# A change to a kernel

A Trainium2 kernel in Tile. Each change is traced through the code before it is run; then its result is given, and at the end why.

## The inputs

From the reference program:

~~~python
D_MODEL = 2048
BATCH = 1
SEQ = 256
DEPTH = 2
DEC_BATCH = 8
DEC_SEQ = 8
PAST_LEN = 2048
PAGE_SIZE = 128
S5_WIDTH = D_MODEL // 2
S5_GROUP = 16
S5_GROUPS = S5_WIDTH // S5_GROUP
S5_STATE = 64
LRU_WIDTH = D_MODEL // 2
LRU_BLOCKS = 8
LRU_BLOCK = LRU_WIDTH // LRU_BLOCKS
CONV_WIDTH = 4
LRU_C = 8.0
RET_HEADS = 8
RET_DK = 128
RET_DV = 128
RET_WIDTH = RET_HEADS * RET_DV
RET_CHUNK = 128
ROPE_BASE = 10000.0
NORM_EPS = 1e-6
GN_EPS = 1e-5
IN_SIZES = (S5_WIDTH, S5_WIDTH, LRU_WIDTH, LRU_WIDTH, RET_HEADS * RET_DK, RET_HEADS * RET_DK,
            RET_WIDTH, RET_WIDTH, D_MODEL, D_MODEL, D_MODEL)
N_IN = sum(IN_SIZES)
kernel_name = 'hybrid_s5_rglru_retention_step'
~~~

The reference program's inputs, by name, type and shape:

~~~text
x_prompt: float32 [1, 256, 2048]
x_sample: float32 [8, 8, 2048]
state_s5_re: float32 [2, 8, 64, 64]
state_s5_im: float32 [2, 8, 64, 64]
state_lru: float32 [2, 8, 1024]
state_conv: float32 [2, 8, 3, 1024]
state_ret: float32 [2, 8, 8, 128, 128]
norm_g: float32 [2, 2048]
w_in: float32 [2, 2048, 14336]
s5_lambda_re: float32 [2, 64, 64]
s5_lambda_im: float32 [2, 64, 64]
s5_log_dt: float32 [2, 64]
s5_b_re: float32 [2, 64, 64, 16]
s5_b_im: float32 [2, 64, 64, 16]
s5_c_re: float32 [2, 64, 16, 64]
s5_c_im: float32 [2, 64, 16, 64]
s5_d: float32 [2, 1024]
s5_w_glu: float32 [2, 1024, 1024]
s5_b_glu: float32 [2, 1024]
lru_conv_w: float32 [2, 4, 1024]
lru_conv_b: float32 [2, 1024]
lru_w_a: float32 [2, 8, 128, 128]
lru_b_a: float32 [2, 1024]
lru_w_x: float32 [2, 8, 128, 128]
lru_b_x: float32 [2, 1024]
lru_lambda: float32 [2, 1024]
ret_gn_g: float32 [2, 1024]
w_branch_s5: float32 [2, 1024, 2048]
w_branch_lru: float32 [2, 1024, 2048]
w_branch_ret: float32 [2, 1024, 2048]
w_out: float32 [2, 2048, 2048]
final_norm_g: float32 [2048]
~~~

## The kernel

This version passes the check below. Parts that the changes do not touch are left out, as marked.

~~~python
import math
from contextlib import ExitStack
import numpy as np
import concourse.bass as bass
import concourse.bacc as bacc
import concourse.tile as tile
from concourse import mybir
from concourse.bass_utils import run_bass_kernel_spmd
F32 = mybir.dt.float32
F32R = mybir.dt.float32r
I32 = mybir.dt.int32
AF = mybir.ActivationFunctionType
OP = mybir.AluOpType
PSUM = bass.MemoryType.PSUM
DRAM = bass.MemoryType.DRAM
DEPTH, D, W = 2, 2048, 1024
SEQ, NB, NS, PAST = 256, 8, 8, 2048
# ... lines 18 to 27 stand in the diff
PV = dict(norm=0, s5d=16, bglu=24, convw=32, convb=64, ba=72, bx=80, lam=88, gn=96, fin=104)
NPV = 120
INPUTS = ['x_prompt', 'x_sample', 'state_s5_re', 'state_s5_im', 'state_lru', 'state_conv', 'state_ret',
# ... lines 31 to 34 left out
OUTPUTS = [('y_prompt', (1, SEQ, D)), ('y_sample', (NB, NS, D)),
# ... lines 36 to 39 left out
K_ZP, K_ZS, K_GP, K_G2, K_MC, K_MB, K_VM = 0, 16, 24, 56, 88, 90, 92
NK = 100
def shape_constants():
    f = np.float32
    half = DK // 2
# ... lines 45 to 49 left out
    lg = np.log1p(-np.exp2(-5.0 - np.arange(HEADS)))
# ... lines 51 to 54 left out
    sm = np.zeros((128, NK))
# ... lines 56 to 58 left out
    for h in range(HEADS):
# ... lines 60 to 66 left out
        for s in range(4):
            v = 1.0 if s < 2 else g
            sm[:, K_GP + 4 * h + s] = v
            sm[:, K_G2 + 4 * h + s] = v * v
    for t in range(2):
        sm[:, K_MC + t] = ((p // 16) % 2 == t)
        sm[:, K_MB + t] = (p // 64 == t)
# ... lines 74 to 88 stand in the diff
    def add(self, o, a, b):
        self.tt(o, a, b, OP.add)
# ... lines 91 to 118 stand in the diff
        return self.pvv.tile(shape, dt, name=name, tag="v")
    def rt(self, shape, dt=F32, name="rt"):
        return self.pr.tile(shape, dt, name=name, tag="r")
    def ps(self, name="ps"):
        return self.pside.tile([128, 512], F32, name=name, tag="s")
# ... lines 124 to 141 left out
    def rsqrt_vec(self, out, v, t):
        self.ts(out.bitcast(I32), v.bitcast(I32), 1, OP.logical_shift_right)
        self.ts(out.bitcast(I32), out.bitcast(I32), -1.0, OP.mult, 1597463007.0, OP.add)
        for _ in range(3):
            self.mul(t, out, out)
            self.stt(t, t, -0.5, v, OP.mult, OP.mult)
            self.stt(out, t, 1.5, out, OP.add, OP.mult)
    def constants(self):
        nc, I = self.nc, self.I
# ... lines 151 to 172 stand in the diff
        self.ts(t, p[:, :NPV], 1.0, OP.mult)
        self.pv[l] = t
    def pcol(self, l, key, i):
        c = PV[key] + i
        return self.pv[l][:, c:c + 1]
    def norm_begin(self):
        self.acc = self.vt([128, T], name="acc")
        self.nacc = 0
    def norm_feed(self, k, x32, g):
        xh = self.pxg.tile([128, T], F32R, name="xh", tag=f"xh{k}")
        xl = self.pxg.tile([128, T], F32R, name="xl", tag=f"xl{k}")
        self.copy(xh, x32, scale=g)
        self.stt(xl, x32, g, xh.bitcast(F32), OP.mult, OP.subtract)
        self.xh[k], self.xl[k] = xh, xl
        self.sumsq(x32)
    def sumsq(self, x32):
        if self.nacc == 0:
            self.act(self.acc, x32, AF.Square)
        else:
            sq = self.vt([128, T], name="sq")
# ... lines 193 to 195 left out
    def norm_end(self):
        yield
        p = self.ps()
        self.nc.tensor.matmul(p[:, :T], self.ones, self.acc, start=True, stop=True)
        v = self.vt([128, T])
        t = self.vt([128, T])
        self.ts(v, p[:, :T], 1.0 / D, OP.mult, EPS, OP.add)
        self.rstd = self.pl.tile([128, T], F32, name="rstd", tag="rstd")
# ... lines 204 to 240 stand in the diff
        nxt = [0]
        def col(n=1):
# ... lines 243 to 252 stand in the diff
            b = self.wt([128, 32, 16], name="s5b")
            nc.sync.dma_start(b, I[nm][l].rearrange("(q g) p c -> (g p) q c", g=2))
            B.append(b)
# ... lines 256 to 297 left out
        lamr = self.pl.tile([128, 32], F32, name="lamr", tag="lamr")
        lami = self.pl.tile([128, 32, 2], F32, name="lami", tag="lami")
# ... lines 300 to 302 left out
        self.lamr, self.lami = lamr, lami
        nr, ni = col(), lami[:, :, 1]
        self.ts(nr, lamr, -1.0, OP.add)
        den, t2, cre, cim = col(), col(), col(), col()
# ... lines 307 to 312 left out
        self.add(cre, cre, t2)
        self.mul(cre, cre, den)
        yield
        self.mul(cim, ni, lr0)
# ... lines 317 to 334 stand in the diff
        ct = self.pct.tile([128, 2, 32, 32], F32, name="ct", tag="ct")
        self.ct = ct
        for i, nm in enumerate(('s5_c_re', 's5_c_im')):
# ... lines 338 to 420 stand in the diff
        t2 = self.pcs.tile(sh, F32, name="cs2", tag="cs2")
        g.tensor_tensor(t1, old, lr, op=OP.mult)
        g.tensor_tensor(t2, self.swap(old), li, op=OP.mult)
        g.tensor_tensor(t1, t1, new, op=OP.add)
        g.tensor_tensor(new, t1, t2, op=OP.add)
    def swap(self, a):
        ap = [list(d) for d in a.ap]
        off = a.offset + ap[2][0]
# ... lines 429 to 521 stand in the diff
        self.GH = self.ph.tile([128, 2, 8, T], F32R, name="GH", tag="H")
        for j in range(4):
            self.spawn(self.s5_gelu_pair(j))
# ... lines 525 to 535 left out
        self.act(q, q, AF.Sigmoid, scale=2.0 * math.sqrt(2.0 / math.pi))
# ... lines 537 to 551 left out
    def lru_setup(self, l):
        nc, I = self.nc, self.I
        t = self.pl.tile([128, 20, 8], F32, name="lt", tag="lt")
        lam = self.pv[l][:, PV['lam']:PV['lam'] + 8]
        cs = [t[:, i] for i in range(20)]
        na, e, s, z, q = cs[5:10]
        self.ts(na, lam, -1.0, OP.mult)
        self.tt(na, na, lam, OP.min)
        yield from self.exp_vec(e, na, cs[0:5])
        self.ts(s, e, 2.0, OP.add)
        nc.vector.reciprocal(s, s)
        self.mul(s, s, e)
        self.mul(z, s, s)
        self.ts(q, z, 1.0 / 17, OP.mult)
        for k in (15, 13, 11, 9, 7, 5, 3):
            self.stt(q, q, 1.0 / k, z, OP.add, OP.mult)
        yield
        self.stt(q, q, 1.0, s, OP.add, OP.mult)
# ... lines 570 to 576 stand in the diff
        self.lst = self.pl.tile([128, 8, 36], F32, name="lst", tag="lst")
        yield 2
        p = self.ps()
        for k in range(8):
            nc.tensor.transpose(p[:, k * 32:(k + 1) * 32], r[:, k * 128:(k + 1) * 128], self.ident[:32, :32])
        yield
        self.lin = self.pl.tile([128, 8, 32], F32, name="lin", tag="lin")
        self.copy(self.lin.rearrange("p k r -> p (k r)"), p[:, :256])
# ... lines 585 to 593 stand in the diff
        for n in range(2):
            self.mul(us[:, n, :, 3:], pt[:, n, SEQ:T].rearrange("p (b s) -> p b s", s=NS),
                     self.rstd[:, SEQ:].rearrange("p (b s) -> p b s", s=NS))
# ... lines 597 to 602 left out
        for n in range(2):
            while self.lbusy >= 2:
# ... lines 605 to 610 stand in the diff
                self.stt(xc, u[:, n, k:k + CONVW], self.pcol(l, 'convw', 8 * k + b), xc, OP.mult, OP.add)
            self.copy(self.lst[:, b, 9:12], u[:, n, SEQ:SEQ + 3])
            self.copy(self.lst[:, b, 12:36].rearrange("p (b k) -> p b k", k=3), us[:, n, :, 8:11])
            self.spawn(self.lru_blk(l, b, xc, wg[:, :, n]))
            yield
# ... lines 616 to 649 stand in the diff
        self.copy(self.lst[:, b, 1:9], h[:, S0 + 7:S0 + 85:11])
        while not self.flag.get(('zl', l, j)):
# ... lines 652 to 667 left out
    def lru_out(self, l):
        nc, O = self.nc, self.O
        yield
        o = self.rt([36, W], name="lo")
        for half in range(2):
# ... lines 673 to 682 left out
    def silu_z(self, l, store, key, j, pt):
# ... lines 684 to 691 left out
        self.flag[key, l, j] = True
# ... lines 693 to 699 left out
    def ret_qk(self, l, m, which, pt):
        nc = self.nc
        raw = self.wt([128, 2, T], name="rraw")
# ... lines 703 to 721 left out
        self.ret[which, m] = a
        self.flag[which, l, m] = True
# ... lines 724 to 728 left out
        vt = self.wt([128, 2, 2, 128], name="rvt")
# ... lines 730 to 741 left out
        nc, I, O, sm = self.nc, self.I, self.O, self.sm
# ... lines 743 to 785 left out
        vt, vs = self.ret.pop(('v', m))
        po = []
# ... lines 788 to 812 left out
        v, rs, t = (vv[:, i] for i in range(3))
# ... lines 814 to 820 left out
        on = []
# ... lines 822 to 869 left out
        self.sg[j] = g
        return
        yield
    def merge(self, br, j, pt):
        g = self.sg.pop(j)
        if br == 0:
            if j % 2 == 0:
                self.mg[j // 2] = self.pmg.tile([128, 4, T], F32, name="mg", tag="mg")
# ... lines 878 to 890 left out
    def out_proj(self, l, j, pt):
        nc = self.nc
        xo = self.xo.pop(j)
# ... lines 894 to 909 left out
        self.ytok[j] = yt
# ... lines 911 to 921 left out
        self.xo[j] = x
    def finish(self):
        nc, O = self.nc, self.O
# ... lines 925 to 930 left out
        v, rs, t = (vv[:, i] for i in range(3))
# ... lines 932 to 945 left out
    def blocks(self):
        I = self.I
        for l in range(DEPTH):
# ... lines 949 to 952 left out
            def yb(kind, k):
                return self.yhl[k // 2][:, kind, k % 2]
            def inp(col, fn, *a):
# ... lines 956 to 967 stand in the diff
                yield ('call', lambda l=l, m=m: self.spawn(self.ret_heads(l, m)), ())
                yield inp(C_Q + 256 * m, self.ret_qk, l, m, 'q')
                yield inp(C_K + 256 * m, self.ret_qk, l, m, 'k')
                yield inp(C_V + 256 * m, self.ret_v, l, m)
                yield inp(C_ZR + 256 * m, self.silu_z, l, self.szr, 'zr', m)
            for j in range(4):
                yield inp(C_Z5 + 256 * j, self.silu_z, l, self.sz5, 'z5', j)
            yield ('call', lambda l=l: self.spawn(self.s5_gelu(l)), ())
            yield from self.merge_blocks(l, 1, inp, wb['ret'], yb, C_GR)
# ... lines 977 to 982 stand in the diff
                yield ('call', self.x_prefetch, (l, j))
                yield (w_out[:, 256 * j:256 * j + 256], 16, lambda kind, k: self.M[:, kind, k],
                       self.out_proj, (l, j))
    def merge_blocks(self, l, br, inp, wb, yb, cg):
# ... lines 987 to 989 left out
        for j in range(1, 8):
            yield inp(cg + 256 * j, self.gate, j)
            yield br_blk(j - 1)
        yield br_blk(7)
# ... lines 994 to 1007 stand in the diff
        for b in self.blocks():
            if b[0] == 'call':
                calls.setdefault(nblk, []).append(b[1:])
                continue
# ... lines 1012 to 1018 stand in the diff
                t = self.praw.tile([128, 4, 256], F32, name="raw", tag="raw")
                nc.sync.dma_start(t, b[0][c * 512:(c + 1) * 512, :].rearrange("(k p) n -> p k n", p=128))
                raw[i] = t
        def prep(u):
            i, h = divmod(u, 2)
            if i < len(chunks):
                hi = self.phl.tile([128, 2, 256], F32R, name="whi", tag="whi")
                lo = self.phl.tile([128, 2, 256], F32R, name="wlo", tag="wlo")
                self.split(hi, lo, raw[i][:, 2 * h:2 * h + 2])
# ... lines 1028 to 1049 stand in the diff
                for n in range(2):
                    for kk in range(2):
                        k = 4 * c + 2 * h + kk
                        xh, xl = b[2](0, k), b[2](1, k)
                        o = pt[:, n, :T]
                        cs = slice(n * 128, (n + 1) * 128)
# ... lines 1056 to 1068 stand in the diff
    def build(self):
        tc = self.tc
        with ExitStack() as st:
            def pool(name, bufs, **k):
                return st.enter_context(tc.tile_pool(name=name, bufs=bufs, **k))
# ... lines 1074 to 1077 left out
            self.pxg = pool("pxg", 1)
            self.ph = pool("ph", 1)
            self.pmg = pool("pmg", 4)
# ... lines 1081 to 1087 stand in the diff
            self.pside = pool("pside", 4, space=PSUM)
# ... lines 1089 to 1099 stand in the diff
    arrays = {n: np.ascontiguousarray(inputs[n]) for n in INPUTS}
    arrays.update(consts)
    nc = bacc.Bacc("TRN2", target_bir_lowering=False, num_devices=1, dynamic_dma_scratch_size=1024)
    I = {n: nc.dram_tensor(n, a.shape, mybir.dt.from_np(a.dtype), kind="ExternalInput").ap()
         for n, a in arrays.items()}
    O = {n: nc.dram_tensor(n, s, F32, kind="ExternalOutput").ap() for n, s in OUTPUTS}
# ... lines 1106 to 1109 left out
~~~

## The check

Each version is built for the chip and then run in the instruction-level simulator with its race detector on. The run must end, and the outputs must be finite and agree with the reference within bounds. A version can fail by a data race, a semaphore race, a deadlock, NaN or inf, wrong values, a read of memory that it has not written, or a refusal by the build. The simulator fills memory that was never written with NaN and refuses most reads of bytes that still belong to an earlier tile. Tile gives a tile its slot at its first write; tiles of one tag take their slots in the order in which the code first writes them, while other ready work may be reordered; a deadlock over slots is found when the kernel is built. The race detector takes semaphore waits and drains, with what follows from them, as order. Queue order serves between TensorE's matmuls and transposes, except in the row-tile case below; on another engine it does not order a compute instruction's write after an earlier compute instruction's read, whatever the distance. It also counts as data races, when nothing orders them, two engines on one PSUM bank and 32-partition quadrant, reads included; two matmuls from different row tiles of one tiling mode into one bank and quadrant; and two Pool instructions in which different Q7 cores both read or both write the same 16 partitions, the cores being counted from each operand's start partition. A wait on an engine's compute instruction covers its earlier compute instructions. Most reads of SBUF or PSUM bytes last written under another tensor's name are refused, padding included.

## Change 1, to the kernel above

~~~diff
--- before.py
+++ after.py
@@ -18,10 +18,12 @@
 T = SEQ + NB * NS
 HEADS, DK = 8, 128
 EPS, GN_EPS = 1e-6, 1e-5
+SLOT, BEHIND = 3.26, 99
 C_U5, C_Z5, C_UL, C_ZL, C_Q, C_K, C_V, C_ZR = (i * W for i in range(8))
 C_G5, C_GL, C_GR = 8 * W, 8 * W + D, 8 * W + 2 * D
 N_IN = 8 * W + 3 * D
-HT = 160
+HP, HC = SEQ // 2, SEQ // 2 + 1 + 5 * NB
+HN = HC - 1
 PADW = 3 + SEQ + NB * (NS + 3)
 CONVW = PADW - 3
 S0 = 3 + SEQ
@@ -74,15 +76,20 @@
     for b in range(NB):
         sm[:64, K_VM + b] = (bj == b)
     return dict(c_rope=rope, c_dm=dm.astype(f), c_dms=dms.astype(f), c_sm=sm.astype(f),
-                c_ident=np.eye(128, dtype=f)), [float(np.exp(NS * lg[h])) for h in range(HEADS)]
+                c_ident=np.eye(128, dtype=f), c_pair=np.kron(np.eye(4), np.ones((32, 32))).astype(f)), [float(np.exp(NS * lg[h])) for h in range(HEADS)]
 class Program:
     def __init__(self, nc, tc, I, O, gamma8):
         self.nc, self.tc, self.I, self.O, self.g8 = nc, tc, I, O, gamma8
         self.gens = []
         self.flag = {}
+        self.load = dict(dve=0.0, act=0.0)
+        self.table = None
         self.xh, self.xl, self.yhl, self.szl, self.szr, self.sz5 = ({} for _ in range(6))
-        self.mg, self.sg, self.ret, self.xo, self.pv, self.ytok = ({} for _ in range(6))
+        self.mg, self.sg, self.ret, self.xo, self.pv, self.ytok, self.xin = ({} for _ in range(7))
+    def dve(self, o, rate=1.04):
+        self.load['dve'] += 0.065 + rate * 1e-3 * math.prod(o.shape[1:])
     def tt(self, o, a, b, op):
+        self.dve(o)
         self.nc.vector.tensor_tensor(o, a, b, op=op)
     def mul(self, o, a, b):
         self.tt(o, a, b, OP.mult)
@@ -91,28 +98,43 @@
     def sub(self, o, a, b):
         self.tt(o, a, b, OP.subtract)
     def ts(self, o, a, s1, op0, s2=None, op1=None):
+        self.dve(o, 0.6)
         if op1 is None:
             self.nc.vector.tensor_scalar(o, a, s1, None, op0=op0)
         else:
             self.nc.vector.tensor_scalar(o, a, s1, s2, op0=op0, op1=op1)
     def stt(self, o, a, s, b, op0, op1):
+        self.dve(o)
         self.nc.vector.scalar_tensor_tensor(o, a, s, b, op0=op0, op1=op1)
     def act(self, o, a, f, **k):
+        self.load['act'] += 0.08 + 0.92e-3 * math.prod(o.shape[1:])
+        if f not in (AF.Copy, AF.Square) and f != self.table:
+            self.load['act'] += 1.3
+            self.table = f
         self.nc.scalar.activation(o, a, f, **k)
     def copy(self, o, a, **k):
-        self.nc.scalar.activation(o, a, AF.Copy, **k)
-    def spawn(self, g):
-        self.gens.append([g, 0])
+        self.act(o, a, AF.Copy, **k)
+    def spawn(self, g, late=0):
+        e = [g, 0, late]
+        self.gens.append(e)
+        self.gens.sort(key=lambda e: e[2])
+        return e
     def step(self):
+        for k in self.load:
+            self.load[k] = max(0.0, self.load[k] - SLOT)
         for e in list(self.gens):
             if e[1] > 0:
                 e[1] -= 1
                 continue
-            try:
-                r = next(e[0])
-                e[1] = (r or 1) - 1
-            except StopIteration:
-                self.gens.remove(e)
+            if max(self.load.values()) > BEHIND:
+                continue
+            self.advance(e)
+    def advance(self, e):
+        try:
+            r = next(e[0])
+            e[1] = (r or 1) - 1
+        except StopIteration:
+            self.gens.remove(e)
     def wt(self, shape, dt=F32, name="wt"):
         return self.pw.tile(shape, dt, name=name, tag="w")
     def vt(self, shape, dt=F32, name="vt"):
@@ -151,22 +173,26 @@
         pc = self.pc
         self.ident = pc.tile([128, 128], F32, name="ident")
         nc.scalar.dma_start(self.ident, I['c_ident'])
+        self.pmask = pc.tile([128, 128], F32, name="pmask")
+        nc.scalar.dma_start(self.pmask, I['c_pair'])
         self.sm = pc.tile([128, NK], F32, name="sm")
         nc.scalar.dma_start(self.sm, I['c_sm'])
         self.ones = pc.tile([128, 128], F32, name="ones")
         nc.vector.memset(self.ones, 1.0)
     def params(self, l):
         nc, I = self.nc, self.I
-        row = self.wt([NPV, 128], name="prow")
+        q = nc.sync if l else nc.scalar
+        row = self.vt([NPV, 128], name="prow")
         def ld(key, src, n):
-            nc.scalar.dma_start(row[PV[key]:PV[key] + n, :], src.rearrange("(k p) -> k p", p=128))
+            q.dma_start(row[PV[key]:PV[key] + n, :], src.rearrange("(k p) -> k p", p=128))
         ld('norm', I['norm_g'][l], 16)
         ld('fin', I['final_norm_g'], 16)
         for key, nm in (('s5d', 's5_d'), ('bglu', 's5_b_glu'), ('convb', 'lru_conv_b'), ('ba', 'lru_b_a'),
                         ('bx', 'lru_b_x'), ('lam', 'lru_lambda'), ('gn', 'ret_gn_g')):
             ld(key, I[nm][l], 8)
-        nc.scalar.dma_start(row[PV['convw']:PV['convw'] + 32, :],
+        q.dma_start(row[PV['convw']:PV['convw'] + 32, :],
                             I['lru_conv_w'][l].rearrange("k (b p) -> (k b) p", p=128))
+        yield 2
         p = self.ps()
         nc.tensor.transpose(p[:, :NPV], row, self.ident[:NPV, :NPV])
         t = self.pc.tile([128, NPV], F32, name=f"pv{l}")
@@ -204,37 +230,26 @@
         self.rsqrt_vec(self.rstd, v, t)
     def rs2(self, n=2):
         return self.rstd[:, None, :].to_broadcast([128, n, T])
-    def load_x(self):
+    def x_load(self, q):
         nc, I = self.nc, self.I
-        xp = I['x_prompt'][0].rearrange("(c p) d -> p c d", p=128)
-        xs = I['x_sample'].rearrange("b s d -> (b s) d")
-        self.norm_begin()
-        xt = {}
-        def ld(q):
-            a = self.rt([128, 2, 512], name="xin")
-            nc.sync.dma_start(a, xp[:, :, q * 512:(q + 1) * 512])
-            b = self.wt([64, 512], name="xsin")
-            nc.scalar.dma_start(b, xs[:, q * 512:(q + 1) * 512])
-            xt[q] = (a, b)
-        ld(0)
-        ld(1)
-        for k in range(16):
-            q, c = divmod(k, 4)
-            if c == 0 and q + 2 < 4:
-                ld(q + 2)
-            a, b = xt[q]
+        a = self.rt([128, 2, 512], name="xin")
+        nc.sync.dma_start(a, I['x_prompt'][0].rearrange("(c p) d -> p c d", p=128)[:, :, q * 512:(q + 1) * 512])
+        b = self.wt([64, 512], name="xsin")
+        nc.scalar.dma_start(b, I['x_sample'].rearrange("b s d -> (b s) d")[:, q * 512:(q + 1) * 512])
+        self.xin[q] = a, b
+    def x_group(self, q):
+        nc = self.nc
+        a, b = self.xin.pop(q)
+        for c in range(4):
+            k = 4 * q + c
             p = self.ps()
             for s in range(2):
                 nc.tensor.transpose(p[:, s * 128:(s + 1) * 128], a[:, s, c * 128:(c + 1) * 128], self.ident)
             nc.tensor.transpose(p[:, 256:T], b[:, c * 128:(c + 1) * 128], self.ident[:64, :64])
+            self.norm_feed(k, p[:, :T], self.pcol(0, 'norm', k))
             x32 = self.vt([128, T], name="x32")
             self.ts(x32, p[:, :T], 1.0, OP.mult)
             nc.sync.dma_start(self.xs[0][k * 128:(k + 1) * 128, :], x32)
-            if k == 0:
-                self.params(0)
-            self.norm_feed(k, x32, self.pcol(0, 'norm', k))
-        for _ in self.norm_end():
-            pass
     def s5_setup(self, l):
         nc, I = self.nc, self.I
         t = self.rt([128, 32, 32], name="s5t")
@@ -243,10 +258,10 @@
             c = nxt[0]
             nxt[0] += n
             return t[:, c] if n == 1 else t[:, c:c + n]
-        rows = self.wt([96, 128], name="s5row")
+        rt = self.wt([96, 130], name="s5row")
+        rows, ld = rt[:, :128], rt[:, 128:130]
         nc.sync.dma_start(rows[0:32], I['s5_lambda_re'][l].rearrange("(q g) p -> q (g p)", g=2))
         nc.sync.dma_start(rows[32:64], I['s5_lambda_im'][l].rearrange("(q g) p -> q (g p)", g=2))
-        ld = self.wt([96, 2], name="s5ld")
         nc.sync.dma_start(ld[64:96], I['s5_log_dt'][l].rearrange("(q g) -> q g", g=2))
         B = []
         for nm in ('s5_b_re', 's5_b_im'):
@@ -317,18 +332,30 @@
         self.mul(t2, nr, li0)
         self.sub(cim, cim, t2)
         self.mul(cim, cim, den)
-        bb = [self.wt([128, 32, 16], name=f"bb{c}") for c in range(2)]
+        l2r = self.pl.tile([128, 32], F32, name="l2r", tag="l2r")
+        l2i = self.pl.tile([128, 32, 2], F32, name="l2i", tag="l2i")
+        self.mul(l2r, lamr, lamr)
+        self.mul(t2, ni, ni)
+        self.sub(l2r, l2r, t2)
+        self.stt(l2i[:, :, 1], lamr, 2.0, ni, OP.mult, OP.mult)
+        self.ts(l2i[:, :, 0], l2i[:, :, 1], -1.0, OP.mult)
+        self.l2r, self.l2i = l2r, l2i
+        yield
+        g = nc.gpsimd
         tmp = self.wt([128, 32, 16], name="s5bt")
-        crb = cre[:, :, None].to_broadcast([128, 32, 16])
-        cib = cim[:, :, None].to_broadcast([128, 32, 16])
-        self.mul(bb[0], B[0], crb)
-        self.mul(tmp, B[1], cib)
-        self.sub(bb[0], bb[0], tmp)
-        self.mul(bb[1], B[1], crb)
-        yield
-        self.mul(tmp, B[0], cib)
-        self.add(bb[1], bb[1], tmp)
-        self.bb = bb
+        def cmul(out, xr, xi, yr, yi):
+            yr, yi = (v[:, :, None].to_broadcast([128, 32, 16]) for v in (yr, yi))
+            g.tensor_tensor(out[:, 0], xr, yr, op=OP.mult)
+            g.tensor_tensor(tmp, xi, yi, op=OP.mult)
+            g.tensor_tensor(out[:, 0], out[:, 0], tmp, op=OP.subtract)
+            g.tensor_tensor(out[:, 1], xi, yr, op=OP.mult)
+            g.tensor_tensor(tmp, xr, yi, op=OP.mult)
+            g.tensor_tensor(out[:, 1], out[:, 1], tmp, op=OP.add)
+        bb = self.rt([128, 2, 32, 16], name="bb")
+        bl = self.rt([128, 2, 32, 16], name="bl")
+        cmul(bb, B[0], B[1], cre, cim)
+        cmul(bl, bb[:, 0], bb[:, 1], lamr, ni)
+        self.bb = bl, bb
         self.flag['bb', l] = True
     def s5_ct(self, l):
         nc, I = self.nc, self.I
@@ -338,83 +365,105 @@
             c = self.wt([128, 8, 64], name="s5c")
             nc.sync.dma_start(c, I[nm][l].rearrange("(k g) c p -> (g c) k p", g=8))
             yield 2
-            ex = self.rt([128, 8, 2, 64], name="s5ce")
             for k in range(0, 8, 4):
+                ex = self.wt([128, 4, 2, 64], name="s5ce")
                 for g in range(2):
-                    self.nc.gpsimd.tensor_scalar(ex[:, k:k + 4, g], c[:, k:k + 4],
-                                                 self.sm[:, K_MC + g:K_MC + g + 1], None, op0=OP.mult)
-            yield 2
-            for k in range(0, 8, 4):
+                    nc.gpsimd.tensor_scalar(ex[:, :, g], c[:, k:k + 4], self.sm[:, K_MC + g:K_MC + g + 1], None,
+                                            op0=OP.mult)
+                yield 2
                 p = self.ps()
                 for q in range(4):
                     nc.tensor.transpose(p[:, q * 128:(q + 1) * 128],
-                                        ex[:, k + q].rearrange("a g p -> a (g p)"), self.ident)
+                                        ex[:, q].rearrange("a g p -> a (g p)"), self.ident)
                 yield
                 self.copy(ct[:, i, 4 * k:4 * k + 16].rearrange("a q c -> a (q c)"), p,
                           scale=-1.0 if i else 1.0)
                 yield
+        self.flag['ct', l] = True
     def s5_u(self, l, j, pt):
         nc = self.nc
-        u = self.wt([128, 2, T], name="u5")
-        self.mul(u, pt[:, :, :T], self.rs2())
-        yield
-        nc.sync.dma_start(self.du[j * 256:(j + 1) * 256, :].rearrange("(n p) t -> p n t", p=128), u)
+        u = self.wt([128, 2, 2, HC], name="u5")
+        self.mul(u[:, :, :, :HP], pt[:, :, :SEQ].rearrange("p n (j r) -> p n r j", r=2),
+                 self.rstd[:, :SEQ].rearrange("p (j r) -> p r j", r=2)[:, None].to_broadcast([128, 2, 2, HP]))
+        rs = self.rstd[:, SEQ:].rearrange("p (b i r) -> p r b i", b=NB, r=2)
+        for n in range(2):
+            self.mul(u[:, n, :, HP + 1:].rearrange("p r (b e) -> p r b e", e=5)[:, :, :, 0:4],
+                     pt[:, n, SEQ:T].rearrange("p (b i r) -> p r b i", b=NB, r=2), rs)
+        nc.gpsimd.memset(u[:, :, :, HP:HC:5], 0.0)
+        yield
+        nc.sync.dma_start(self.du[j * 256:(j + 1) * 256].rearrange("(n p) r c -> p n r c", p=128), u)
         yield
         self.flag['u5', l, j] = True
-    def s5_inputs(self, l, par):
+    def s5_inputs(self, l):
         nc = self.nc
-        if par == 0:
-            self.H = self.ph.tile([128, 32, 2, HT + 1], F32, name="H", tag="H")
-        for blk in range(par, 8, 2):
-            while not self.flag.get(('u5', l, blk // 2)):
+        self.H = H = self.ph.tile([128, 32, 2, HC], F32, name="H", tag="H")
+        for j in range(4):
+            while not self.flag.get(('u5', l, j)):
                 yield
-            usf = self.pmg.tile([128, 4, T], F32, name="usf", tag="mg")
-            for kind in range(4):
-                nc.sync.dma_start(usf[kind * 32:(kind + 1) * 32],
-                                  self.du[blk * 128:(blk + 1) * 128, :].rearrange("(q c) t -> c q t", c=32))
+            ust = self.wt([128, 4, HN], name="ust")
+            for a in range(2):
+                for r in range(2):
+                    src = self.du[j * 256:(j + 1) * 256, r, :HN].rearrange("(q a c) t -> a c q t", a=2, c=32)
+                    nc.sync.dma_start(ust[a * 64 + r * 32:a * 64 + r * 32 + 32], src[a])
             while not self.flag.get(('bb', l)):
                 yield
-            yield
-            ust = self.pmg.tile([128, 4, T], F32R, name="ust", tag="mg")
-            self.copy(ust, usf)
-            bst = self.rt([128, 2, 4, 4, 32], name="bst")
-            for c in range(2):
-                for g in range(2):
-                    self.ts(bst[:, c, :, 2, g * 16:(g + 1) * 16], self.bb[c][:, 4 * blk:4 * blk + 4],
-                            self.sm[:, K_MB + g:K_MB + g + 1], OP.mult)
-            yield
-            self.sub(ust[64:128], usf[64:128], ust[64:128].bitcast(F32))
-            for c in range(2):
-                self.copy(bst[:, c, :, 0].bitcast(F32R), bst[:, c, :, 2])
-            yield
-            for c in range(2):
-                self.sub(bst[:, c, :, 1].bitcast(F32R), bst[:, c, :, 2], bst[:, c, :, 0])
-            for c in range(2):
-                nc.vector.tensor_copy(bst[:, c, :, 2:4], bst[:, c, :, 0:2])
-            yield
-            w = self.py.tile([128, 2, 4, 128], F32R, name="w5", tag="y")
-            for c in range(2):
+            for blk in (2 * j, 2 * j + 1):
+                bst = self.wt([128, 2, 4, 2, 2, 16], name="bst")
+                for c in range(2):
+                    for r in range(2):
+                        for g in range(2):
+                            nc.gpsimd.tensor_scalar(bst[:, c, :, r, g], self.bb[r][:, c, 4 * blk:4 * blk + 4],
+                                                    self.sm[:, K_MB + g:K_MB + g + 1], None, op0=OP.mult)
+                yield 2
+                w = self.wt([128, 2, 2, 128], name="w5")
                 p = self.ps()
-                for q in range(4):
-                    nc.tensor.transpose(p[:, q * 128:(q + 1) * 128],
-                                        bst[:, c, q].rearrange("a k m -> a (k m)"), self.ident)
-                self.copy(w[:, c].rearrange("a q m -> a (q m)"), p)
-            yield
-            stg = self.pmg.tile([128, 4, 2, HT], F32, name="stg", tag="mg")
-            for q in range(4):
                 for c in range(2):
-                    p = self.ps()
-                    nc.tensor.matmul(p[:, :T], w[:, c, q], ust[:, q], start=True, stop=True)
-                    if c:
-                        self.copy(self.H[:, 4 * blk + q, c, 1:], p[:, :HT])
-                        self.copy(stg[:, q, c], p[:, HT:T])
-                    else:
-                        self.ts(self.H[:, 4 * blk + q, c, 1:], p[:, :HT], 1.0, OP.mult)
-                        self.ts(stg[:, q, c], p[:, HT:T], 1.0, OP.mult)
-                if q % 2:
+                    for qq in range(2):
+                        i = 2 * c + qq
+                        nc.tensor.transpose(p[:, i * 128:(i + 1) * 128],
+                                            bst[:, c, 2 * qq:2 * qq + 2].rearrange("a q r g c -> a (q r g c)"),
+                                            self.ident)
+                while not self.flag.get(('ct', l)):
                     yield
-            nc.sync.dma_start(self.ds1[:, 8 * blk:8 * blk + 8, :], stg.rearrange("p q c t -> p (q c) t"))
-            self.flag['S', l, blk] = True
+                k0 = self.vt([128, 128], name="k0")
+                pk = self.ps()
+                for c in range(2):
+                    for q in range(4):
+                        nc.tensor.matmul(pk[q * 32:(q + 1) * 32, :128],
+                                         bst[:, c, q, 1].rearrange("a g c -> a (g c)"),
+                                         self.ct[:, c, 4 * blk:4 * blk + 4].rearrange("a q c -> a (q c)"),
+                                         start=c == 0, stop=c == 1, tile_position=(0, q * 32),
+                                         skip_group_check=True)
+                yield
+                self.copy(w.rearrange("a c q m -> a (c q m)"), p)
+                self.mul(k0, pk[:, :128], self.pmask)
+                yield
+                nc.sync.dma_start(self.dk[:, blk], k0)
+                for qq in range(2):
+                    pp = []
+                    for a in range(2):
+                        p = self.ps()
+                        for c in range(2):
+                            nc.tensor.matmul(p[:, c * HN:(c + 1) * HN], w[a * 64:a * 64 + 64, c, qq],
+                                             ust[a * 64:a * 64 + 64, 2 * (blk % 2) + qq], start=True, stop=True,
+                                             skip_group_check=True)
+                        pp.append(p)
+                    yield
+                    for a in range(2):
+                        self.copy(H[:, 4 * blk + 2 * qq + a, :, 1:],
+                                  pp[a][:, :2 * HN].rearrange("p (c t) -> p c t", c=2))
+        for c, nm in enumerate(('state_s5_re', 'state_s5_im')):
+            src = self.I[nm][l].rearrange("b (q g) p -> (b q) (g p)", g=2)
+            for hf in range(2):
+                r = self.vt([128, 128], name="h0r")
+                nc.sync.dma_start(r, src[hf * 128:(hf + 1) * 128])
+                yield 2
+                p = self.ps()
+                nc.tensor.transpose(p[:, :128], r, self.ident)
+                yield
+                a = HP + 1 + 20 * hf
+                self.copy(H[:, :, c, a:a + 16:5], p[:, :128].rearrange("p (b q) -> p q b", b=4))
+        self.spawn(self.s5_chain(l))
     def cstep(self, new, old, lr, li, sh):
         g = self.nc.gpsimd
         t1 = self.pcs.tile(sh, F32, name="cs1", tag="cs1")
@@ -429,93 +478,103 @@
         ap[2][0] = -ap[2][0]
         return bass.AP(tensor=a.tensor, offset=off, ap=ap)
     def s5_chain(self, l):
-        nc = self.nc
-        while not all(self.flag.get(('S', l, b)) for b in range(8)):
-            yield
-        H, lr2 = self.H, self.lamr[:, :, None].to_broadcast([128, 32, 2])
-        for j in range(2, HT + 1):
-            self.cstep(H[:, :, :, j], H[:, :, :, j - 1], lr2, self.lami, [128, 32, 2])
-        nc.gpsimd.tensor_copy(H[:, :, :, 0], H[:, :, :, HT])
-        yield int(HT * 1.43 / 3.26) - 16
-        h0 = self.wt([128, 32, 2, NB], name="h0")
-        for c, nm in enumerate(('state_s5_re', 'state_s5_im')):
-            src = self.I[nm][l].rearrange("b (q g) p -> (b q) (g p)", g=2)
-            for hf in range(2):
-                r = self.vt([128, 128], name="h0r")
-                nc.sync.dma_start(r, src[hf * 128:(hf + 1) * 128])
+        nc, H, g = self.nc, self.H, self.nc.gpsimd
+        g.memset(H[:, :, :, 0], 0.0)
+        lr2 = self.l2r[:, :, None].to_broadcast([128, 32, 2])
+        for j in range(1, HP):
+            self.cstep(H[:, :, :, j + 1], H[:, :, :, j], lr2, self.l2i, [128, 32, 2])
+        sh = [128, 32, NB]
+        cols = H[:, :, :, HP + 1:].rearrange("p q c (b e) -> p q c b e", e=5)
+        for i in range(4):
+            for c in range(2):
+                old, oth, new = cols[:, :, c, :, i], cols[:, :, 1 - c, :, i], cols[:, :, c, :, i + 1]
+                t1 = self.vt(sh, name="cb1")
+                t2 = self.vt(sh, name="cb2")
+                self.mul(t1, old, self.l2r[:, :, None].to_broadcast(sh))
+                self.mul(t2, oth, self.l2i[:, :, c:c + 1].to_broadcast(sh))
+                self.add(t1, t1, t2)
+                self.add(new, new, t1)
                 yield 2
-                p = self.ps()
-                nc.tensor.transpose(p[:, :128], r, self.ident)
-                yield
-                self.copy(h0[:, :, c, hf * 4:hf * 4 + 4], p[:, :128].rearrange("p (b q) -> p q b", b=4))
-        yield 6
-        yield from self.s5_y(l, 0)
-        nc.sync.dma_start(H[:, :, :, 1:].rearrange("p q c t -> p (q c) t"), self.ds1)
-        for j in range(1, SEQ - HT + 1):
-            self.cstep(H[:, :, :, j], H[:, :, :, j - 1], lr2, self.lami, [128, 32, 2])
-        a = SEQ - HT + 1
-        yield 8
-        n = 0
-        for _ in self.sample_chain(H, h0, a):
-            n += 2
-            yield 2
-        yield int((SEQ - HT) * 1.43 / 3.26) - n - 2
-        yield from self.s5_y(l, 1)
-        st = [(H[:, :, c, a - 1], self.O[('s5_re_p', 's5_im_p')[c]][l, 0], 32) for c in range(2)]
+        yield int(HP * 1.43 / 3.26) - 16
+        a = HP
+        st = [(H[:, :, c, a], self.O[('s5_re_p', 's5_im_p')[c]][l, 0], 32) for c in range(2)]
         for c in range(2):
             o = self.O[('s5_re_s', 's5_im_s')[c]][l]
             for hf in range(2):
-                st.append((H[:, :, c, a + 7 + 32 * hf:a + 7 + 32 * hf + 25:8].rearrange("p q b -> p b q"),
-                           o[4 * hf:4 * hf + 4], 128))
+                b = HP + 5 + 20 * hf
+                st.append((H[:, :, c, b:b + 16:5].rearrange("p q b -> p b q"), o[4 * hf:4 * hf + 4], 128))
         for src, dst, n in st:
-            cp = self.wt([128, 128], name="so")
+            cp = self.vt([128, 128], name="so")
             if n == 32:
-                self.ts(cp[:, :32], src, 1.0, OP.mult)
+                self.copy(cp[:, :32], src)
                 dst = dst.rearrange("(q g) p -> q (g p)", g=2)
             else:
-                self.ts(cp.rearrange("p (b q) -> p b q", b=4), src, 1.0, OP.mult)
+                self.copy(cp.rearrange("p (b q) -> p b q", b=4), src)
                 dst = dst.rearrange("b (q g) p -> (b q) (g p)", g=2)
             yield
             p = self.ps()
             nc.tensor.transpose(p[:n, :128], cp[:, :n], self.ident)
-            o = self.wt([128, 128], name="so2")
+            o = self.vt([128, 128], name="so2")
             self.copy(o[:n], p[:n, :128])
             yield
             nc.sync.dma_start(dst, o[:n])
+        while not self.flag.get(('st', l, 3)):
+            yield
+        yield from self.s5_y(l)
         self.flag['s5done', l] = True
-    def sample_chain(self, H, h0, a):
-        cols = H[:, :, :, a:a + 64].rearrange("p q c (b s) -> p q c b s", s=NS)
-        sh = [128, 32, NB]
-        for s in range(NS):
-            old = h0 if s == 0 else cols[:, :, :, :, s - 1]
-            new = cols[:, :, :, :, s]
-            for c in range(2):
-                t1 = self.vt(sh, name="cb1")
-                t2 = self.vt(sh, name="cb2")
-                self.mul(t1, old[:, :, c], self.lamr[:, :, None].to_broadcast(sh))
-                self.mul(t2, old[:, :, 1 - c], self.lami[:, :, c:c + 1].to_broadcast(sh))
-                self.add(t1, t1, t2)
-                self.add(new[:, :, c], new[:, :, c], t1)
-            yield
-    def s5_y(self, l, w):
-        nc = self.nc
+    def s5_y(self, l):
+        nc, H, g = self.nc, self.H, self.nc.gpsimd
+        k0 = self.rt([128, 8, 128], name="k0a")
+        nc.sync.dma_start(k0, self.dk)
         for half in range(2):
-            def rows(d):
-                return d[half * 512:(half + 1) * 512, w * HT:(w + 1) * HT].rearrange("(n p) t -> p n t", p=128)
-            u = self.wt([128, 4, HT], name="yu")
-            nc.sync.dma_start(u, rows(self.du))
-            y = self.wt([128, 4, HT], name="yo")
-            for b in range(4):
-                blk = half * 4 + b
-                p = self.ps()
-                for c in range(2):
-                    for q in range(4):
-                        nc.tensor.matmul(p[q * 32:(q + 1) * 32, :HT], self.ct[:, c, 4 * blk + q],
-                                         self.H[:, 4 * blk + q, c, 1:], start=c == 0, stop=c == 1,
-                                         tile_position=(0, q * 32))
-                yield
-                self.stt(y[:, b], u[:, b], self.pcol(l, 's5d', blk), p[:, :HT], OP.mult, OP.add)
-            nc.sync.dma_start(rows(self.dy), y)
+            q0 = 16 * half
+            ct = self.ct[:, :, q0:q0 + 16]
+            cl = self.rt([128, 2, 16, 32], name="cl")
+            tmp = self.wt([128, 16, 32], name="clt")
+            lr = self.lamr[:, q0:q0 + 16, None].to_broadcast([128, 16, 32])
+            li = self.lami[:, q0:q0 + 16, 1:2].to_broadcast([128, 16, 32])
+            g.tensor_tensor(cl[:, 0], ct[:, 0], lr, op=OP.mult)
+            g.tensor_tensor(tmp, ct[:, 1], li, op=OP.mult)
+            g.tensor_tensor(cl[:, 0], cl[:, 0], tmp, op=OP.add)
+            g.tensor_tensor(cl[:, 1], ct[:, 1], lr, op=OP.mult)
+            g.tensor_tensor(tmp, ct[:, 0], li, op=OP.mult)
+            g.tensor_tensor(cl[:, 1], cl[:, 1], tmp, op=OP.subtract)
+            for j in (2 * half, 2 * half + 1):
+                def rows(d):
+                    return d[j * 256:(j + 1) * 256].rearrange("(n p) r c -> p n r c", p=128)
+                u = self.wt([128, 2, 2, HC], name="yu")
+                nc.sync.dma_start(u, rows(self.du))
+                yield 2
+                y = self.wt([128, 2, T], name="yo")
+                for n in range(2):
+                    blk = 2 * j + n
+                    p = self.ps()
+                    pe, po = p[:, :HN], p[:, HN:2 * HN]
+                    nc.tensor.matmul(pe, k0[:, blk], u[:, n, 0, :HN], start=True, stop=False,
+                                     skip_group_check=True)
+                    for c in range(2):
+                        for q in range(4):
+                            m = 4 * (blk % 4) + q
+                            nc.tensor.matmul(pe[q * 32:(q + 1) * 32], cl[:, c, m], H[:, q0 + m, c, :HN],
+                                             start=False, stop=c == 1, tile_position=(0, q * 32),
+                                             skip_group_check=True)
+                    for c in range(2):
+                        for q in range(4):
+                            m = 4 * (blk % 4) + q
+                            nc.tensor.matmul(po[q * 32:(q + 1) * 32], ct[:, c, m], H[:, q0 + m, c, 1:],
+                                             start=c == 0, stop=c == 1, tile_position=(0, q * 32),
+                                             skip_group_check=True)
+                    yield
+                    d = self.pcol(l, 's5d', blk)
+                    pp = p[:, :2 * HN].rearrange("p (r t) -> p r t", r=2)
+                    self.stt(y[:, n, :SEQ].rearrange("p (j r) -> p r j", r=2), u[:, n, :, :HP], d,
+                             pp[:, :, :HP], OP.mult, OP.add)
+                    for r in range(2):
+                        def smp(v):
+                            return bass.AP(tensor=v.tensor, offset=v.offset, ap=[v.ap[0], [5, NB], [1, 4]])
+                        self.stt(y[:, n, SEQ:].rearrange("p (b i r) -> p r b i", b=NB, r=2)[:, r],
+                                 smp(u[:, n, r, HP + 1:]), d, smp(pp[:, r, HP + 1:]), OP.mult, OP.add)
+                nc.sync.dma_start(self.dy[j * 256:(j + 1) * 256, :].rearrange("(n p) t -> p n t", p=128), y)
     def s5_gelu(self, l):
         while not self.flag.get(('s5done', l)):
             yield
@@ -570,7 +629,8 @@
         self.ts(cs[10], lam, -1.0, OP.mult, 0.0, OP.max)
         self.stt(cs[10], q, 2.0, cs[10], OP.mult, OP.add)
         self.ts(cs[11], cs[10], 4.0, OP.mult)
-        self.sp4 = cs[11]
+        self.ts(cs[12], cs[10], -8.0, OP.mult)
+        self.sp4, self.sp8 = cs[11], cs[12]
         r = self.rt([32, W], name="lrow")
         nc.sync.dma_start(r[0:24], I['state_conv'][l].rearrange("b k c -> (b k) c"))
         nc.sync.dma_start(r[24:32], I['state_lru'][l])
@@ -585,9 +645,6 @@
         self.flag['lru', l] = True
     def lru_u(self, l, j, pt):
         nc, I = self.nc, self.I
-        wg = self.wt([128, 2, 2, 128], name="lw")
-        nc.sync.dma_start(wg[:, 0], I['lru_w_a'][l, 2 * j:2 * j + 2].rearrange("n c d -> c n d"))
-        nc.sync.dma_start(wg[:, 1], I['lru_w_x'][l, 2 * j:2 * j + 2].rearrange("n c d -> c n d"))
         u = self.wt([128, 2, PADW], name="lu")
         self.mul(u[:, :, 3:S0], pt[:, :, :SEQ], self.rs2()[:, :, :SEQ])
         us = u[:, :, S0:].rearrange("p n (b e) -> p n b e", e=11)
@@ -605,6 +662,10 @@
                 yield
             self.lbusy += 1
             b = 2 * j + n
+            if n == 0:
+                wg = self.wt([128, 2, 2, 128], name="lw")
+                nc.sync.dma_start(wg[:, 0], I['lru_w_a'][l, b:b + 2].rearrange("n c d -> c n d"))
+                nc.sync.dma_start(wg[:, 1], I['lru_w_x'][l, b:b + 2].rearrange("n c d -> c n d"))
             xc = self.vt([128, CONVW], name="lxc")
             self.ts(xc, u[:, n, 0:CONVW], self.pcol(l, 'convw', b), OP.mult, self.pcol(l, 'convb', b), OP.add)
             for k in range(1, 4):
@@ -616,34 +677,37 @@
     def lru_blk(self, l, b, xc, wg):
         nc = self.nc
         j, n = divmod(b, 2)
+        yield
         r = self.vt([128, CONVW], name="lr")
         i = self.vt([128, CONVW], name="li")
+        pp = []
         for k, dst, key in ((0, r, 'ba'), (1, i, 'bx')):
             p = self.ps()
             nc.tensor.matmul(p[:, :CONVW], wg[:, k], xc, start=True, stop=True)
+            pp.append((dst, p, key))
+        yield
+        for dst, p, key in pp:
             self.act(dst, p[:, :CONVW], AF.Sigmoid, bias=self.pcol(l, key, b))
+        self.mul(i, i, xc)
+        yield
+        e = self.vt([128, CONVW], name="le")
+        self.act(e, r, AF.Exp, scale=self.sp8[:, b:b + 1])
         self.act(r, r, AF.Tanh, scale=self.sp4[:, b:b + 1])
+        yield
         s = self.vt([128, CONVW + 8], name="ls")
         sq = s[:, :CONVW]
         self.act(sq, r, AF.Sqrt)
         yield
-        self.mul(i, i, xc)
-        rec = xc
-        self.ts(rec, r, 1.0, OP.add)
-        nc.vector.reciprocal(rec, rec)
-        self.ts(sq, sq, 1e-18, OP.max)
-        q = self.vt([128, CONVW], name="lq")
-        nc.vector.reciprocal(q, sq)
-        self.mul(q, q, r)
-        self.add(sq, sq, q)
-        yield
-        self.mul(sq, sq, rec)
+        self.stt(e, e, 1.0, r, OP.add, OP.mult)
+        self.ts(e, e, -1.0, OP.mult, 1.0, OP.add)
+        self.stt(sq, e, 1.0, sq, OP.add, OP.mult)
         self.mul(i, i, sq)
-        self.ts(rec, rec, 2.0, OP.mult, -1.0, OP.add)
-        nc.vector.memset(rec[:, S0 - 1:S0 + 77:11], 0.0)
+        nc.vector.memset(e[:, S0 - 1:S0 + 77:11], 0.0)
         nc.vector.tensor_copy(i[:, S0 - 1:S0 + 77:11], self.lin[:, b, 24:32])
+        yield
         h = s
-        nc.vector.tensor_tensor_scan(h[:, :CONVW], rec, i, 0.0, op0=OP.mult, op1=OP.add)
+        self.dve(sq)
+        nc.vector.tensor_tensor_scan(h[:, :CONVW], e, i, 0.0, op0=OP.mult, op1=OP.add)
         self.lbusy -= 1
         yield
         self.copy(self.lst[:, b, 0:1], h[:, SEQ - 1:SEQ])
@@ -956,12 +1020,11 @@
                 return (w_in[:, col:col + 256], 16, xn, fn, a)
             yield ('call', self.layer_start, (l,))
             for j in range(4):
+                yield inp(C_UL + 256 * j, self.lru_u, l, j)
+                yield inp(C_ZL + 256 * j, self.silu_z, l, self.szl, 'zl', j)
+            yield ('call', self.s5_begin, (l,))
+            for j in range(4):
                 yield inp(C_U5 + 256 * j, self.s5_u, l, j)
-            for z, j in ((1, 0), (1, 1), (0, 0), (0, 1), (1, 2), (0, 2), (0, 3), (1, 3)):
-                if z:
-                    yield inp(C_ZL + 256 * j, self.silu_z, l, self.szl, 'zl', j)
-                else:
-                    yield inp(C_UL + 256 * j, self.lru_u, l, j)
             yield from self.merge_blocks(l, 0, inp, wb['lru'], yb, C_GL)
             yield ('call', self.ret_begin, ())
             for m in range(4):
@@ -977,6 +1040,7 @@
             for j in range(4):
                 yield (w_glu[:, 256 * j:256 * j + 256], 8, lambda kind, k: self.GH[:, kind, k],
                        self.s5_glu, (l, j))
+            yield ('call', self.next_layer, (l + 1,))
             yield from self.merge_blocks(l, 2, inp, wb['s5'], yb, C_G5)
             yield ('call', self.norm_begin, ())
             for j in range(8):
@@ -994,14 +1058,22 @@
     def layer_start(self, l):
         self.nl = self.lbusy = 0
         self.lhalf = {}
-        for g in (self.s5_setup(l), self.s5_ct(l), self.lru_setup(l), self.s5_inputs(l, 0),
-                  self.s5_inputs(l, 1), self.s5_chain(l)):
-            self.spawn(g)
-        if l + 1 < DEPTH:
-            self.spawn(self.late_params(l + 1))
-    def late_params(self, l):
-        yield 20
-        self.params(l)
+        if l == 0:
+            self.spawn(self.lru_setup(l))
+            self.spawn(self.first_setup())
+    def first_setup(self):
+        yield 18
+        self.spawn(self.s5_setup(0), 1)
+        yield 16
+        self.spawn(self.s5_ct(0), 1)
+    def s5_begin(self, l):
+        self.spawn(self.s5_inputs(l), 1)
+    def next_layer(self, l):
+        if l < DEPTH:
+            yield from self.params(l)
+            self.spawn(self.lru_setup(l), 1)
+            self.spawn(self.s5_setup(l), 1)
+            self.spawn(self.s5_ct(l), 1)
     def stream(self, ahead=3, halves=3):
         nc = self.nc
         chunks, calls, nblk = [], {}, 0
@@ -1012,7 +1084,9 @@
             for c in range(b[1] // 4):
                 chunks.append((nblk, c, b))
             nblk += 1
-        raw, hl = {}, {}
+        first = [x for p in zip(chunks[0:4], chunks[4:8]) for x in p]
+        chunks[:8] = first
+        raw, hl, pts = {}, {}, {}
         def load(i):
             if i < len(chunks):
                 _, c, b = chunks[i]
@@ -1028,22 +1102,46 @@
                 hl[u] = hi, lo
                 if h:
                     del raw[i]
-        def run(fn, a):
+        def run(fn, a, now=False):
             g = fn(*a)
-            if g is not None:
-                self.spawn(g)
-        for i in range(ahead + 1):
-            load(i)
+            if hasattr(g, '__next__'):
+                e = self.spawn(g)
+                if now:
+                    self.advance(e)
+                    e[1] += 1
+        def call(nb):
+            for fn, a in calls.pop(nb, []):
+                run(fn, a)
+        pre = self.params(0)
+        next(pre)
+        self.x_load(0)
+        load(0)
+        load(1)
+        self.x_load(1)
+        load(2)
+        load(3)
+        for _ in pre:
+            pass
+        self.norm_begin()
+        self.x_group(0)
         for u in range(halves):
             prep(u)
-        done = None
+        self.x_load(2)
+        self.x_group(1)
+        done = []
         for i, (nb, c, b) in enumerate(chunks):
-            load(i + ahead + 1)
+            if i:
+                load(i + ahead)
             if c == 0:
-                for fn, a in calls.get(nb, []):
-                    run(fn, a)
-                pt = self.pmain.tile([128, 2, 512], F32, name="pt", tag="pt")
-            nk = b[1]
+                call(nb)
+                pts[nb] = self.pmain.tile([128, 2, 512], F32, name="pt", tag="pt")
+            if i in (2, 4):
+                self.x_group(i // 2 + 1)
+                if i == 2:
+                    self.x_load(3)
+                else:
+                    self.spawn(self.norm_end())
+            nk, pt = b[1], pts[nb]
             for h in range(2):
                 prep(2 * i + h + halves)
                 hi, lo = hl.pop(2 * i + h)
@@ -1056,13 +1154,13 @@
                         nc.tensor.matmul(o, hi[:, kk, cs], xh, start=k == 0, stop=False)
                         nc.tensor.matmul(o, hi[:, kk, cs], xl, start=False, stop=False)
                         nc.tensor.matmul(o, lo[:, kk, cs], xh, start=False, stop=k == nk - 1)
-            if done:
-                run(*done)
-                done = None
+            if done and i >= done[0][0]:
+                run(*done.pop(0)[1:], now=True)
             self.step()
             if c == nk // 4 - 1:
-                done = (b[3], b[4] + (pt,))
-        run(*done)
+                done.append((i + 1, b[3], b[4] + (pts.pop(nb),)))
+        for d in done:
+            run(*d[1:])
         while self.gens:
             self.step()
         self.finish()
@@ -1081,7 +1179,7 @@
             self.py = pool("py", 4)
             self.praw = pool("praw", 4)
             self.phl = pool("phl", 4)
-            self.pw = pool("pw", 11)
+            self.pw = pool("pw", 10)
             self.pvv = pool("pvv", 8)
             self.pr = pool("pr", 3)
             self.pmain = pool("pmain", 2, space=PSUM)
@@ -1089,11 +1187,10 @@
             dr = pool("scratch", 1, space=DRAM)
             st.enter_context(tc.manual_schedule())
             self.xs = [dr.tile([D, T], F32, name=f"xs{l}") for l in range(DEPTH)]
-            self.du = dr.tile([W, T], F32, name="du")
+            self.du = dr.tile([W, 2, HC], F32, name="du")
+            self.dk = dr.tile([128, 8, 128], F32, name="dk")
             self.dy = dr.tile([W, T], F32, name="dy")
-            self.ds1 = dr.tile([128, 64, HT], F32, name="ds1")
             self.constants()
-            self.load_x()
             self.stream()
 def kernel(**inputs):
     consts, gamma8 = shape_constants()
~~~

### Trace

1. The diff, in order.
- Constants: `HP` = 128, `HC` = 128+1+40 = 169, `HN` = 168. `HT` is removed. A `c_pair` mask is added.
- Helpers: engine load counters, `late` in `spawn`, `advance`, and a gate `BEHIND`.
- `params` becomes a generator and its row moves to tag v. `load_x` splits into `x_load` and `x_group`.
- `s5_setup`: `l2r` and `l2i` are new, and `bb`/`bl` (tag r) are made on Pool. `s5_ct` stages move to tag w and a flag `ct` is set.
- `s5_u`, `s5_inputs`, `s5_chain`, `s5_y`: the recurrence runs over pairs of steps, with `du` as [W,2,169] and a new `dk`. `ds1` is gone.
- LRU: `sp8`, a new gate formula, a later `wg`, more yields.
- Stream: the first two blocks interleave over both `pt` slots, next-layer setup moves earlier, and pw goes 11→10.

2. `s5_u` coverage. Prompt columns are 0..127. Samples go to 129+5b+{0..3}. `memset(u[:, :, :, HP:HC:5], 0.0)` covers 128, 133, ..., 168, which is nine columns. The union is 0..168, so the DMA to `du` reads no unwritten byte. The patterns have three free dimensions at most.

3. Does `ust` match its weights? Row = 64q+32a+c within 256, placed at partition 64a+32r+c. The transposed `bst` row order (q r g c) gives 64a+32r+16g+c. With `ust[..., 2*(blk%2)+qq]` the channel group is 2qq+a, and the result goes to `H[:, 4*blk+2*qq+a]`. They match.

4. Row tiles. `w[a*64:a*64+64]` uses K=64 at partitions 0 and 64, two row tiles. The PSUM page of the Trainium skill warns about two row tiles in one bank and quadrant. Here `p = self.ps()` sits inside `for a`, so each has its own bank. c=0 and c=1 share a row tile, with columns 0..167 and 168..335. The second `start` clears only bits, and the first group is already complete.

5. `H` contents. Copies write columns 1..168 for all 32 groups (blk 0..7, qq, a). `g.memset(H[:, :, :, 0], 0.0)` writes column 0. Initial sample states overwrite 129+5b: a=129 gives 129, 134, 139, 144, and hf=1 gives 149..164. `cstep` runs j=1 (column 2) to j=127 (column 128), which is the final prompt state, and `a = HP` reads it. The sample loop makes e=1..4, ending at 133+5b. `b = HP + 5 + 20*hf` reads 133..148 and 153..168. Correct.

6. Algebra of the pair step. h[2j+1] = λ²h[2j-1] + λB·u[2j] + B·u[2j+1]. `self.bb = bl, bb` gives r=0 λB and r=1 B. `l2r` = lr²−li² and `l2i` = ∓2·lr·li, the sign pair that `cstep` expects. `cl` is Crλr−Ciλi, then −Ciλr−Crλi, since `ct[:,1]` holds −Ci. The direct term is BᵀC, with cross products between 32-channel groups removed by `pmask`. Used as lhsT it maps input to output channels. Correct.

7. `s5_y` accumulation in one bank. The `k0` matmul with start=True clears and sets all four quadrants on columns 0..167. The eight `cl` matmuls with start=False add there. Then `po` with start=c==0 clears the bank's bits per quadrant, while `pe` is complete and its data stays. `po` c=1 adds onto bits set by c=0. All use row tile 0, so queue order serves. Each `stt` takes one PSUM input. `smp` on `pp[:, r, HP+1:]` reaches 35+3=38 of 39 elements, within bounds.

8. `dk` is fully written (blk 0..7) before `self.spawn(self.s5_chain(l))`, and read only in `s5_y`. `k0` for `pk` needs `self.ct`, guarded by `flag 'ct'`. The chain also waits for `('st', l, 3)`; its setter is not among the printed lines.

9. LRU formula. With t = tanh(4·sp·r) and a = exp(−8·sp·r), 1−a = t(1+a). The code forms (e+1)·r, then 1 minus it, so a is recovered. (a+1)·√t = 2√t/(1+t) = √(1−a²). `cs[12]` lies within 20 columns and is not a scratch column of `exp_vec` (0..4).

10. Tag v, 8 slots. Can two blocks in flight plus tails exceed it? Per block `xc`,`r`,`i` are live first, `xc` ends at `mul(i, i, xc)`, then `r`,`i`,`e`,`s` are live. Blocks are a yield apart, and the older one runs first in a step. When the younger writes `s` (4 live), the older has finished with `r` (3 live), total 7. An older tail adds at most one if it ends promptly; its last lines are left out.

11. Tag s, 4 PSUM slots. `lru_blk` holds two across a yield; the next block writes after the earlier one reads. `s5_inputs` may hold one while waiting for `ct`, and `s5_ct` one: 2+1+1 = 4. Later `p` and `pk` with two from `lru_blk` also make 4. It fits exactly.

12. Tag r, 3 slots. `bb` and `bl` live until the last `bst`; `s5t` ends with the first `cmul` pair and the `ni` read, leaving one slot for `lo`. All three are 4096 B. In layer 1 they live through out-projection; printed r users there (`lrow`, `s5t`) are short. Whether `xo` takes r is not shown.

13. Stream order. chunks 0..7 become (0,0),(1,0),(0,1),(1,1),... `x_group(2)` comes at i=2, before k=8 at i=4. `x_group(3)` comes at i=4, before k=12 at i=6. `norm_end` is spawned at i=4 and sets `rstd` at i=5; `lru_u` runs at i=7. Block 2 at i=8 reuses the first `pt`, whose reads were emitted at i=7. Loads: 0..3 up front, then `load(i + ahead)` from i=1 gives 4, with `raw[0]` already consumed. `hasattr(g, '__next__')` handles the list that `spawn` now returns.

14. `norm_feed` from PSUM: ACT copy reads it, and `stt` has one PSUM input and one SBUF input. `sumsq` begins with an ACT Square; its later branch is partly left out.

15. Next-layer setup overwrites `lamr`, `ct`, `lst` only after the glu blocks of layer 0 were streamed, so layer 0's `s5_y` and LRU are past. `GH` and `H` share one slot, in order.

16. Space. `H` +2048, `pmask` +512, `l2r`+`l2i` +384 = +2944. One pw slot goes, 347·2·4 = 2776 before padding (`lu` stays the largest; `yu` is 2704). Net is about +168 B; the full total cannot be formed.

17. No fault was found. The riskiest new access is the `pe`/`po` pair sharing one bank, closed by `start=False` on the `cl` matmuls and by `po` starting only after `pe` is done. What remains is slot pressure on tags s, r and v, where the counts fit with little to spare. The forecast is a pass.

Verdict before the run: it passes the check (chance of passing: 75 in 100).

### Result

The version passed the check.

## Why change 1 passed

A near version deadlocked:

~~~text
DeadlockException: Deadlock detected!
Tile pt_732 (needed by I-737, InstMatmult from kernel.py::1154) is waiting for a slot of tag 'pt' (without tag= or offset=, a tile's tag is its name) of pool 'pmain' (bufs=2); all of that tag's slots are held by pt_275, pt_325.
Tile whi_749 (needed by I-751, InstActivation from kernel.py::114) is waiting for a slot of tag 'whi' (without tag= or offset=, a tile's tag is its name) of pool 'phl' (bufs=4); all of that tag's slots are held by whi_678, whi_698, whi_714, whi_733.
If the tiles on a line above must be live at the same time, raise bufs= for their tag or give some of them another tag.
  line 1203, in kernel: with tile.TileContext(nc) as tc:
~~~

From that version to this one:

~~~diff
--- before.py
+++ after.py
@@ -259,8 +259,8 @@
             nxt[0] += n
             return t[:, c] if n == 1 else t[:, c:c + n]
-        rows = self.vt([96, 128], name="s5row")
+        rt = self.wt([96, 130], name="s5row")
+        rows, ld = rt[:, :128], rt[:, 128:130]
         nc.sync.dma_start(rows[0:32], I['s5_lambda_re'][l].rearrange("(q g) p -> q (g p)", g=2))
         nc.sync.dma_start(rows[32:64], I['s5_lambda_im'][l].rearrange("(q g) p -> q (g p)", g=2))
-        ld = self.vt([96, 2], name="s5ld")
         nc.sync.dma_start(ld[64:96], I['s5_log_dt'][l].rearrange("(q g) -> q g", g=2))
         B = []
@@ -681,5 +681,4 @@
         r = self.vt([128, CONVW], name="lr")
         i = self.vt([128, CONVW], name="li")
-        e = self.vt([128, CONVW], name="le")
         pp = []
         for k, dst, key in ((0, r, 'ba'), (1, i, 'bx')):
@@ -692,4 +691,5 @@
         self.mul(i, i, xc)
         yield
+        e = self.vt([128, CONVW], name="le")
         self.act(e, r, AF.Exp, scale=self.sp8[:, b:b + 1])
         self.act(r, r, AF.Tanh, scale=self.sp4[:, b:b + 1])
@@ -1159,5 +1159,5 @@
             self.step()
             if c == nk // 4 - 1:
-                done.append((max(i + 1, 8), b[3], b[4] + (pts.pop(nb),)))
+                done.append((i + 1, b[3], b[4] + (pts.pop(nb),)))
         for d in done:
             run(*d[1:])
~~~

The easiest place to break was the interleaved start, where blocks 0 and 1 hold both `pt` slots until chunk 7. `done.append((i + 1, ...))` gives block 0, ending at i=6, a due index of 7. `run(..., now=True)` then emits `lru_u`'s reads of `pt` at once, before its first yield and before block 2 opens a third `pt` at i=8. Block 1's `silu_z`, whose body is left out, is started at i=8, well before block 3 opens at i=12.

The near version had `max(i + 1, 8)`, so block 0's reads were emitted only after chunk 8's two halves. I-737, the first write of pt_732, waits on pt_275 and pt_325. The whi line fits halves 16 to 19 holding all four `phl` slots. whi_749 is half 20, and half 16 is freed only by matmuls stuck on pt_732. The message does not name the link back. Likely the remaining `split` work of half 20 stands ahead of the `pt` reads in Vector's order; `split`'s body is left out.

The deciding rule comes from the stated slot behaviour and the message: a slot's last reads must not stand behind work that needs the slot. The moves of `s5row`, `s5ld` and `e` concern tags that the message does not name; each alone was not run.

On a chip. No chip run of this version is shown, and a pass in the simulator leaves that open.

The trace in hindsight. Step 13 decided it: "Block 2 at i=8 reuses the first `pt`, whose reads were emitted at i=7". It did not mention the `whi` chain that makes lateness fatal.

Step 12 is false in "s5t ends with the first cmul pair and the ni read": `ni` is `lami[:, :, 1]`, in pool `pl`. Of cmul's operands only `cre` and `cim` lie in `s5t`, which ends with the first `cmul`.

Steps 10 to 12 counted only some of the printed users of tags v, s and r (step 10 leaves out `k0`, `h0r`, `cb1` and `cb2` on tag v) and none in left-out lines. Step 16's 168 B assumes one buffer each in `pc` and `pl`, whose lines are left out. Steps 8 and 14 rested partly on left-out lines (the `st` setter, `sumsq`). The pass settles the slot and space doubts for this build; step 17's `pe`/`po` choice was sound, but not where the near version broke.

To carry over. When a stream is changed so that two accumulators occupy both slots of a tag, check that the first one's reads are emitted before the third one's first matmul, and count how far the weight prefetch runs into its own slots meanwhile.
